# A change to a kernel

A Trainium2 kernel in raw Bass for eight cores. Each change is traced through the code before it is run; then its result is given, and at the end why.

## The inputs

From the reference program:

~~~python
D_MODEL = 1024
BATCH = 1
SEQ = 512
DEPTH = 1
CONV_WIDTH = D_MODEL
CONV_K = 3
N_HEADS = 8
HEAD_DIM = D_MODEL // (2 * N_HEADS)
V_DIM = 2 * HEAD_DIM
ATTN_QK = N_HEADS * 2 * HEAD_DIM
ATTN_V = N_HEADS * V_DIM
ROT_DIM = HEAD_DIM // 4
ROPE_THETA = 500000.0
Q_BLOCK = 128
N_KEYS = 128
N_EXPERTS = N_KEYS * N_KEYS
PK_HEADS = 8
PK_DIM = 256
PK_HALF = PK_DIM // 2
PK_TOPK = 16
PEER_CHUNK = 128
ALPHA = (2 * DEPTH) ** 0.25
BETA = (8 * DEPTH) ** -0.25
LN_EPS = 1e-5
IN_WIDTHS = (CONV_WIDTH, CONV_WIDTH, CONV_WIDTH, ATTN_QK, ATTN_QK, ATTN_V, 2 * D_MODEL)
kernel_name = "hybrid_conv_diffattn_peer_deepnorm"
_drawn_inputs = setup_inputs
def setup_inputs(seed: int = 0) -> dict:
    key = jax.random.key(seed)
    ks = jax.random.split(key, 24)
    f32 = jnp.float32
    D = D_MODEL
    sd = D ** -0.5
    nrm = lambda k, shape, s: jax.random.normal(k, shape, f32) * s
    x = jax.random.normal(ks[0], (BATCH, SEQ, D), f32)
    offs = jax.random.randint(ks[1], (BATCH, 1), 0, 4096, dtype=jnp.int32)
    positions = offs + jnp.arange(SEQ, dtype=jnp.int32)[None, :]
    w_in = jnp.concatenate([
        nrm(ks[2], (DEPTH, D, 3 * CONV_WIDTH + 2 * ATTN_QK), sd),
        nrm(ks[3], (DEPTH, D, ATTN_V), sd * BETA),
        nrm(ks[4], (DEPTH, D, 2 * D), sd)], axis=-1)
    return {
        "x": x,
        "positions": positions,
        "w_in": w_in,
        "conv_w": nrm(ks[5], (DEPTH, CONV_K, CONV_WIDTH), CONV_K ** -0.5),
        "conv_b": nrm(ks[6], (DEPTH, CONV_WIDTH), 0.02),
        "gate_b": nrm(ks[7], (DEPTH, 2 * D), 0.1),
        "lambda_q1": nrm(ks[8], (DEPTH, HEAD_DIM), 0.1),
        "lambda_k1": nrm(ks[9], (DEPTH, HEAD_DIM), 0.1),
        "lambda_q2": nrm(ks[10], (DEPTH, HEAD_DIM), 0.1),
        "lambda_k2": nrm(ks[11], (DEPTH, HEAD_DIM), 0.1),
        "subln_g": 1.0 + nrm(ks[12], (DEPTH, V_DIM), 0.02),
        "w_conv_out": nrm(ks[13], (DEPTH, CONV_WIDTH, D), CONV_WIDTH ** -0.5),
        "w_attn_out": nrm(ks[14], (DEPTH, ATTN_V, D), ATTN_V ** -0.5),
        "w_o": nrm(ks[15], (DEPTH, D, D), sd * BETA),
        "ln1_g": 1.0 + nrm(ks[16], (DEPTH, D), 0.02),
        "ln1_b": nrm(ks[17], (DEPTH, D), 0.02),
        "w_pq": nrm(ks[18], (DEPTH, D, PK_HEADS * PK_DIM), sd),
        "sub_keys": nrm(ks[19], (DEPTH, PK_HEADS, 2, N_KEYS, PK_HALF), PK_HALF ** -0.5),
        "u_tab": nrm(ks[20], (DEPTH, N_EXPERTS, D), sd),
        "v_tab": nrm(ks[21], (DEPTH, N_EXPERTS, D), BETA),
        "ln2_g": 1.0 + nrm(ks[22], (DEPTH, D), 0.02),
        "ln2_b": nrm(ks[23], (DEPTH, D), 0.02),
    }
def setup_inputs(seed=0):
    import zlib
    import numpy as np
    out = dict(_drawn_inputs(seed))
    spreads = {}
    factors = {'conv_b': 2.79,
     'lambda_k1': 4.868,
     'lambda_q2': 5.317,
     'subln_g': 3.32,
     'ln2_g': 2.826,
     'ln2_b': 2.909}
    for name, (base, spread) in spreads.items():
        noise = np.random.default_rng([zlib.crc32(name.encode()), seed]).standard_normal(out[name].shape)
        drawn = base * np.exp(spread * noise) if base else spread * noise
        out[name] = __import__('jax').numpy.asarray(drawn.astype(out[name].dtype))
    for name, factor in factors.items():
        out[name] = (out[name] * factor).astype(out[name].dtype)
    return out
~~~

## The kernel

This version passes the check below. Parts that the changes do not touch are left out, as marked.

~~~python
import math
from contextlib import ExitStack
import concourse.bass as bass
import numpy as np
from concourse import mybir
F32 = mybir.dt.float32
F32R = mybir.dt.float32r
I32 = mybir.dt.int32
U32 = mybir.dt.uint32
ACT = mybir.ActivationFunctionType
ALU = mybir.AluOpType
AX = mybir.AxisListType
CORES = 8
P = 128
D = 1024
T = 512
OWN = T // CORES
HALO = 2
TILE = 32
DT = D // P
TT = T // P
HALF = D // 2
HEADS = 8
PAIRS = HEADS // 2
HD = 64
CONV_K = 3
ALPHA = 2 ** 0.25
LAM_INIT = 0.8 - 0.6 * math.exp(0.0)
LN_EPS = 1e-5
SCALE = HD ** -0.5
ROT_DIM = HD // 4
HALF_ROT = ROT_DIM // 2
ROPE_THETA = 500000.0
NEG = -3.0e38
PK_HEADS = 8
FOLDS = PK_HEADS // 2
N_KEYS = 128
TOPK = 16
GROUP = 8
IN_FLIGHT = 8
SLOTS = 24
PAIR_SLOTS = SLOTS // 2
CONV_PARTS = [[f"{name}{c}" for c in range(2 * part, 2 * part + 2) for name in "hc"] for part in range(4)]
ORDER = (["k0"] + ["x"] * TT + ["k1", "k2", "k3"] + ["q"] * DT + ["k4", "k5"] + ["b"] * DT + ["k6", "k7"] + CONV_PARTS[0] + CONV_PARTS[1]
         + ["x_rows"] * TT + CONV_PARTS[2] + CONV_PARTS[3] + ["conv_gate"] * DT + ["attn_gate"] * DT + [f"v{h}" for h in range(HEADS)]
         + ["conv_out"] * DT + ["attn_out"] * DT + ["w_o"] * DT + ["pq01"] * DT + ["pq23"] * DT)
PANELS = len(ORDER)
FIRST = {name: ORDER.index(name) for name in ORDER}
KEY_SLOTS = 6
EARLY = 1 + TT + 1
WO_CHUNKS = (0, 1, 4, 5, 2, 3, 6, 7)
DONE = {name: PANELS - ORDER[::-1].index(name) for name in ORDER}
DONE["k0"] = DONE["x"]
BLOCKS = ["q", "k4", "k5", "b", "h", "c", "conv_gate", "attn_gate", "o",
          "conv_out", "attn_out0", "attn_out1", "w_o", "pq0", "pq1", "pq2", "pq3", "ln2_gain", "ln2_shift"]
TURNS = ["q", "probs0", "probs1", "halo_sums", "probs2", "probs3", "z", "halo", "b", "y", "merged0", "merged1", "moments1", "x1",
         "pq0", "pq1", "pq2", "pq3", "moments2"]
def row(ap, at):
    return ap[:, at:at + 1].rearrange("p a n -> p (a n)")
class Chain:
    def __init__(self, engine, sem):
        self.engine, self.sem, self.n = engine, sem, 0
    def do(self, instruction):
        self.n += 1
        instruction.then_inc(self.sem, 1)
        return self.n
    def after(self, n):
        self.engine.wait_ge(self.sem, n)
    def step(self, instruction):
        self.after(self.do(instruction))
class Banks:
    def __init__(self, ctx, nc, name, order):
        self.order = order
        self.banks = ctx.enter_context(nc.psum_tensor(name, [P, 2, 512], F32))
        self.read = [ctx.enter_context(nc.semaphore(f"{name}_read{b}")) for b in range(2)]
    def __getitem__(self, name):
        return self.banks[:, self.order.index(name) % 2]
    def reading(self, name):
        return self.read[self.order.index(name) % 2]
    def wait_free(self, pe, name):
        if self.order.index(name) >= 2:
            pe.wait_ge(self.reading(name), self.order.index(name) // 2)
        return self[name]
    def wait_read(self, engine, name):
        engine.wait_ge(self.reading(name), self.order.index(name) // 2 + 1)
def tiles(nc, ctx, *named, side="left"):
    return [ctx.enter_context(nc.sbuf_tensor(name, shape, dtype, side=side)) for name, shape, dtype in named]
def sems(nc, ctx, names):
    return [ctx.enter_context(nc.semaphore(n)) for n in names.split()]
class Ring:
    def __init__(self, nc, ctx, panels):
        self.nc, self.panels = nc, panels
        self.rows, = tiles(nc, ctx, ("ring", [P, SLOTS, D], F32))
        self.loaded = [ctx.enter_context(nc.semaphore(f"panels_loaded{s}")) for s in range(PAIR_SLOTS)]
        self.early = [ctx.enter_context(nc.semaphore(f"panel{n}_loaded")) for n in range(EARLY)]
        self.used = ctx.enter_context(nc.semaphore("panels_used"))
    def load(self, sp, pair):
        s = pair % PAIR_SLOTS
        if 2 * pair < EARLY:
            for n in range(2):
                sp.dma_start(self.rows[:, 2 * s + n], self.panels[pair][:, n]).then_inc(self.early[2 * pair + n], 16)
            return
        if pair >= PAIR_SLOTS:
            sp.wait_ge(self.used, 2 * (pair - PAIR_SLOTS) + 2)
        sp.dma_start(self.rows[:, 2 * s:2 * s + 2], self.panels[pair]).then_inc(self.loaded[s], 16)
    def panel(self, engine, n):
        if n < EARLY:
            engine.wait_ge(self.early[n], 16)
        else:
            slot, loads = n % SLOTS, n // SLOTS + 1
            engine.wait_ge(self.loaded[slot // 2], 16 * (loads - 1 if slot < EARLY else loads))
        return self.rows[:, n % SLOTS]
    def folded(self, pe, out, left, first, release=True, columns=slice(0, HALF), chunks=range(DT), begin=True):
        for c in chunks:
            panel = self.panel(pe, first + c)
            for half in range(2):
                last = self.nc.tensor.matmul(out[OWN * half:OWN * half + OWN], left(c),
                                             panel[:, HALF * half + columns.start:HALF * half + columns.stop],
                                             start=(begin and c == 0), stop=(c == DT - 1))
            if release:
                last.then_inc(self.used, 1)
        return last
class FoldedNorm:
    def __init__(self, nc, ctx, name, place):
        self.nc = nc
        self.gain, self.shift, self.stats, self.own, self.spread, self.root, self.eps = tiles(
            nc, place, (f"{name}_gain", [P, HALF], F32), (f"{name}_shift", [P, HALF], F32), (f"{name}_stats", [P, 2, 6], F32),
            (f"{name}_own", [P, 2], F32), (f"{name}_spread", [P, 2], F32), (f"{name}_root", [P, 2], F32),
            (f"{name}_eps", [P, 1], F32), side="right")
        self.loaded, self.repeated, self.kept, self.moments_ready, self.exchanged, self.var_ready, self.root_ready = sems(
            nc, ctx, f"{name}_loaded {name}_repeated {name}_kept {name}_moments_ready {name}_exchanged {name}_var_ready "
            f"{name}_root_ready")
    def load(self, queue, rows, gain, shift):
        for n, source in enumerate((gain, shift)):
            queue.dma_start(rows[2 * n:2 * n + 2], source.rearrange("o (h n) -> (o h) n", h=2)).then_inc(self.loaded, 16)
    def repeat(self, pe, rows, choose, banks):
        pe.wait_ge(self.loaded, 32)
        for n in range(2):
            self.nc.tensor.matmul(banks[n], choose[:, n], rows, start=True, stop=True).then_inc(self.repeated, 1)
    def keep(self, act, banks):
        for n, to in enumerate((self.gain, self.shift)):
            act.wait_ge(self.repeated, n + 1)
            self.nc.scalar.activation(to[:], banks[n], ACT.Copy).then_inc(self.kept, 1)
    def begin(self, chain):
        chain.step(self.nc.vector.memset(self.eps[:], LN_EPS))
    def moments(self, chain, z, written=()):
        for part in range(2):
            if written:
                chain.after(written[part])
            seen = chain.do(self.nc.vector.bn_stats(self.stats[:, part],
                                                    z[:, HALF // 2 * part:HALF // 2 * part + HALF // 2]))
        chain.after(seen)
        self.nc.vector.bn_aggr(self.own[:], self.stats[:].rearrange("p a n -> p (a n)")).then_inc(self.moments_ready, 1)
    def exchange(self, pe, average, out):
        pe.wait_ge(self.moments_ready, 1)
        self.nc.tensor.matmul(out, average[:], self.own[:], start=True, stop=True).then_inc(self.exchanged, 1)
    def take_root(self, act):
        act.wait_ge(self.var_ready, 1)
        self.nc.scalar.activation(self.root[:, 0:1], self.spread[:, 1:2], ACT.Sqrt, bias=self.eps[:]) \
            .then_inc(self.root_ready, 1)
    def normalize(self, dve, chain, z, averages, read, done, parts=1):
        v_, spread, mean, variance = self.nc.vector, self.spread, averages[:, 0:1], averages[:, 1:2]
        dve.wait_ge(self.kept, 2)
        dve.wait_ge(self.exchanged, 1)
        chain.step(v_.tensor_tensor(spread[:, 0:1], self.own[:, 0:1], mean, ALU.subtract))
        v_.scalar_tensor_tensor(spread[:, 1:2], spread[:, 0:1], spread[:, 0:1], variance, ALU.mult, ALU.add) \
            .then_inc(self.var_ready, 1)
        v_.scalar_tensor_tensor(z, z, mean, self.gain[:], ALU.subtract, ALU.mult).then_inc(read[0], 1)
        dve.wait_ge(*read)
        dve.wait_ge(self.root_ready, 1)
        chain.step(v_.reciprocal(self.root[:, 1:2], self.root[:, 0:1]))
        for part in range(parts):
            at = slice(HALF // parts * part, HALF // parts * part + HALF // parts)
            v_.scalar_tensor_tensor(z[:, at], z[:, at], self.root[:, 1:2], self.shift[:, at], ALU.mult, ALU.add) \
                .then_inc(done, 1)
class Shared:
    def __init__(self, nc, ctx, a):
        self.ring = Ring(nc, ctx, a["panels"])
        self.identity, self.average, self.choose, self.x1 = tiles(
            nc, ctx, ("identity", [P, P], F32), ("average", [P, P], F32), ("choose", [4, 2, P], F32), ("x1", [P, HALF], F32))
        self.proj = Banks(ctx, nc, "proj", BLOCKS)
        self.turn = Banks(ctx, nc, "turn", TURNS)
        self.scores = ctx.enter_context(nc.psum_tensor("scores", [P, 4, 512], F32))
        self.turned, self.x1_ready, self.ax_done = sems(nc, ctx, "turned x1_ready ax_done")
    def turn_rows(self, nc, pe, name, rows, count=4):
        out = self.turn.wait_free(pe, name)
        for j in range(count):
            last = nc.tensor.transpose(out[:, P * j:P * j + P], rows(j), self.identity[:])
        last.then_inc(self.turned, 1)
    def wait_turned(self, engine, name):
        groups = [x for x in TURNS if x != "halo_sums" and not x.startswith("moments")]
        engine.wait_ge(self.turned, groups.index(name) + 1)
        return self.turn[name]
class Mixers:
    MAGIC = 1.5 * 2.0 ** 23
    FULL = 2 * math.pi
    FULL_1, FULL_2 = 6.28125, float(np.float32(FULL - 6.28125))
    FULL_3 = FULL - FULL_1 - FULL_2
    HALF_TURN = float(np.nextafter(np.float32(math.pi), np.float32(0)))
    ANGLES = T + HALF_ROT
    def __init__(self, nc, ctx, a, shared):
        self.nc, self.a, self.shared = nc, a, shared
        (self.own, self.halo, self.halo_tile, self.h_rows, self.z_rows, self.b_rows, self.zT, self.halo_rows, self.conv_w,
         self.conv_b, self.o_stat, self.lam, self.freq, self.freq_row, self.own_position) = tiles(
            nc, ctx, ("own", [P, DT, OWN], F32), ("halo", [P, DT, HALO], F32), ("halo_tile", [P, DT, TILE], F32),
            ("h_rows", [P, HALF], F32), ("z_rows", [P, HALF], F32), ("b_rows", [P, HALF], F32), ("zT", [P, DT, HALO + OWN], F32),
            ("halo_rows", [P, HALF], F32), ("conv_w", [P, CONV_K, DT], F32),
            ("conv_b", [P, DT], F32), ("o_stat", [P, 3, PAIRS], F32), ("lam", [P, 8], F32), ("freq", [P, 2], F32),
            ("freq_row", [P, HALF_ROT], F32), ("own_position", [P, 2], F32))
        self.ones, self.gate_rows = tiles(nc, ctx, ("ones", [1, P], F32), ("gate_rows", [4, HALF], F32))
        with ExitStack() as first:
            self.x_hi, self.x_lo, self.wk_hi, self.wk_lo = tiles(
                nc, first, ("x_hi", [P, DT, T], F32R), ("x_lo", [P, DT, T], F32R), ("wk_hi", [P, 2, D], F32R),
                ("wk_lo", [P, 2, D], F32R))
        with ExitStack() as second:
            self.rows_hi, self.rows_lo, self.aT_hi, self.aT_lo = tiles(
                nc, second, ("rows_hi", [P, TT, D], F32R), ("rows_lo", [P, TT, D], F32R),
                ("aT_hi", [P, TT, HEADS * OWN], F32R), ("aT_lo", [P, TT, HEADS * OWN], F32R))
        with ExitStack() as first:
            (self.mask, self.trig, self.kT, self.k_partner, self.q_rows, self.q_rot, self.qT, self.scores_in, self.a_rows,
             self.stat) = tiles(
                nc, first, ("mask", [P, T], F32), ("trig", [P, 2, self.ANGLES], F32), ("kT", [P, KEY_SLOTS, T], F32),
                ("k_partner", [P, T], F32), ("q_rows", [P, 2 * PAIRS, HD], F32),
                ("q_rot", [P, 4, 2 * PAIRS, HALF_ROT], F32), ("qT", [P, 2, PAIRS, P], F32),
                ("scores_in", [P, 2, 2, T], F32), ("a_rows", [P, 2, T], F32), ("stat", [P, 2, 10], F32), side="right")
        with ExitStack() as second:
            (self.axT, self.conv, self.conv_T, self.gate, self.o_rows, self.subln, self.yT, self.mergedT) = tiles(
                nc, second, ("axT", [P, DT, T], F32), ("conv", [P, DT, OWN], F32), ("conv_T", [P, DT, OWN], F32), ("gate", [P, 2, HALF], F32),
                ("o_rows", [P, PAIRS, P], F32),
                ("subln", [P, P], F32), ("yT", [P, PAIRS, P], F32), ("mergedT", [P, 4, P], F32), side="right")
            self.norm = FoldedNorm(nc, ctx, "ln1", second)
        self.norm_rows = self.z_rows[0:4]
        self.branch, self.squares = self.h_rows, self.conv[:].rearrange("p a n -> p (a n)").rearrange("p (a n) -> p a n", n=P)
        self.lam_row = self.a_rows[0:1, 0, 0:4 * HD]
        self.position, self.position_row = self.kT[0:1, 0].bitcast(I32), self.k_partner[0:1]
        self.angle, self.part = (self.scores_in[:, n].rearrange("p a n -> p (a n)")[:, 0:self.ANGLES] for n in range(2))
        (self.tables_loaded, self.position_loaded, self.position_cast, self.rows_spread, self.lam_loaded, self.own_loaded, self.identity_loaded, self.mask_loaded, self.conv_loaded, self.gate_rows_loaded,
         self.subln_loaded, self.x1_loaded, self.wk_hi_taken, self.wk_lo_taken, self.x_hi_taken, self.x_lo_taken, self.early_read,
         self.rows_hi_taken, self.rows_lo_taken, self.tables_ready, self.sin_ready, self.lam_ready, self.lam_exp,
         self.k_ready, self.q_ready, self.qT_clear, self.scored, self.scores_read, self.bias_ready, self.exp_done,
         self.diff_ready, self.aT_hi_ready, self.halo_clear, self.halo_tiled, self.halo_summed, self.c_moved, self.halo_ready, self.z_ready, self.conv_ready, self.axT_ready,
         self.o_sums, self.o_root, self.y_ready, self.attn_out_done, self.merged_ready, self.steps) = sems(
            nc, ctx, "tables_loaded position_loaded position_cast rows_spread lam_loaded own_loaded identity_loaded mask_loaded conv_loaded gate_rows_loaded "
            "subln_loaded x1_loaded wk_hi_taken wk_lo_taken x_hi_taken x_lo_taken early_read "
            "rows_hi_taken rows_lo_taken tables_ready sin_ready lam_ready lam_exp "
            "k_ready q_ready qT_clear scored scores_read bias_ready exp_done "
            "diff_ready aT_hi_ready halo_clear halo_tiled halo_summed c_moved halo_ready z_ready conv_ready axT_ready "
            "o_sums o_root y_ready attn_out_done merged_ready mixer_steps")
    def sync(self, sp, load_keys):
        a, ring = self.a, self.shared.ring
        def own_columns():
            sp.dma_start(self.own[:], a["own_columns"]).then_inc(self.own_loaded, 16)
        def softmax_own():
            sp.dma_start(self.shared.identity[:], a["identity"]).then_inc(self.identity_loaded, 16)
            sp.dma_start(self.mask[:], a["mask"]).then_inc(self.mask_loaded, 16)
        def conv_own():
            sp.dma_start(self.halo[:], a["halo_columns"]).then_inc(self.conv_loaded, 16)
            sp.dma_start(self.conv_w[:], a["conv_w_columns"]).then_inc(self.conv_loaded, 16)
            sp.dma_start(self.conv_b[:], a["conv_b_columns"]).then_inc(self.conv_loaded, 16)
        def residual():
            sp.dma_start(self.shared.average[:], a["average"]).then_inc(self.x1_loaded, 16)
            sp.dma_start(self.shared.x1[:], a["own_rows"]).then_inc(self.x1_loaded, 16)
            self.shared.wait_turned(sp, "z")
            self.norm.load(sp, self.norm_rows, a["ln1_g"], a["ln1_b"])
        others = {FIRST["q"] // 2: own_columns, FIRST["b"] // 2: softmax_own,
                  FIRST["h0"] // 2: conv_own, FIRST["attn_out"] // 2: residual, FIRST["w_o"] // 2: lambda: load_keys(sp)}
        for pair in range(PANELS // 2):
            if pair in others:
                others[pair]()
            ring.load(sp, pair)
    def key_bank(self, head):
        return self.shared.proj[f"k{head}"] if head in (4, 5) else self.shared.scores[:, head % 6]
# ... lines 273 to 289 left out
    def tensor(self, pe):
        nc, shared = self.nc, self.shared
        ring, proj, turn, scores = shared.ring, shared.proj, shared.turn, shared.scores
        def spread_rows():
            pe.wait_ge(self.position_cast, 1)
            nc.tensor.matmul(turn["probs0"], self.ones[:], self.position_row, start=True, stop=True).then_inc(self.rows_spread, 1)
            pe.wait_ge(self.lam_loaded, 64)
            nc.tensor.matmul(turn["q"][:, 0:4 * HD], self.ones[:], self.lam_row, start=True, stop=True) \
                .then_inc(self.rows_spread, 1)
        def turn_queries():
            pe.wait_ge(self.q_ready, 1)
            pe.wait_ge(self.lam_ready, 1)
            pe.wait_ge(self.identity_loaded, 16)
            shared.turn_rows(nc, pe, "q", lambda j: self.q_rows[:, 2 * j:2 * j + 2].rearrange("p a n -> p (a n)"))
# ... lines 304 to 328 left out
        def own_block(name, left, biased=False):
            ring.folded(pe, proj[name] if biased else proj.wait_free(pe, name), left, FIRST[name], begin=not biased)
        def bias(branch, name):
            pe.wait_ge(self.gate_rows_loaded, 32)
            nc.tensor.matmul(proj.wait_free(pe, name), shared.choose[:, branch], self.gate_rows[:], start=True, stop=False)
        def keep_clock(out, operand, count):
            for _ in range(count):
                nc.tensor.matmul(out[:, 0:2 * P], operand[:, 0:P], operand, start=True, stop=True)
# ... lines 337 to 359 left out
        def score(pair):
            shared.turn.wait_read(pe, "q")
            pe.wait_ge(self.k_ready, 8 if pair >= 2 else 2 * pair + 2)
            if pair >= 2:
                pe.wait_ge(self.scores_read, 2 * pair - 2)
            for component in range(2):
                for parity in range(2):
                    head = 2 * pair + parity
                    half, j = head // PAIRS, head % PAIRS
                    last = nc.tensor.matmul(
                        scores[OWN * parity:OWN * parity + OWN, 2 * (pair % 2) + component],
                        self.qT[:, component, j, OWN * half:OWN * half + OWN], self.kT[:, head % KEY_SLOTS], start=True, stop=True)
            last.then_inc(self.scored, 1)
        def turn_probs(pair):
            pe.wait_ge(self.diff_ready, pair + 1)
            shared.turn_rows(nc, pe, f"probs{pair}", lambda j: self.a_rows[:, pair % 2, P * j:P * j + P])
        def own_tokens(c):
            return self.own[:, c]
# ... lines 378 to 440 left out
        ring.folded(pe, out, lambda c: self.conv_T[:, c], FIRST["conv_out"], chunks=range(6, DT))
        def attn_out(part, chunks):
            return ring.folded(pe, proj[f"attn_out{part}"][:, 0:2 * P],
                               lambda c: self.yT[:, c // 2, OWN * (c % 2):OWN * (c % 2) + OWN], FIRST["attn_out"],
                               release=(part == 1), columns=slice(2 * P * part, 2 * P * part + 2 * P), chunks=chunks)
        def turn_merged(part):
            pe.wait_ge(self.merged_ready, part + 1)
            shared.turn_rows(nc, pe, f"merged{part}", lambda j: self.branch[:, P * (2 * part + j):P * (2 * part + j) + P],
                             count=2)
        def w_o(chunks):
            ring.folded(pe, proj["w_o"], lambda n: self.mergedT[:, WO_CHUNKS[n] % 4, OWN * (WO_CHUNKS[n] // 4):
                                                                OWN * (WO_CHUNKS[n] // 4) + OWN],
                        FIRST["w_o"], chunks=chunks)
# ... lines 454 to 458 left out
        turn_merged(0)
        attn_out(1, range(5, DT))
        shared.turn.wait_read(pe, "merged0")
        proj.wait_free(pe, "w_o")
        w_o(range(2))
        turn_merged(1)
        w_o(range(2, 4))
        shared.turn.wait_read(pe, "merged1")
        w_o(range(4, DT))
        pe.wait_ge(self.x1_loaded, 32)
        merged = self.mergedT[:, 0:2].rearrange("p a n -> p (a n)")
        self.norm.repeat(pe, self.norm_rows, shared.choose, [scores[:, 2], scores[:, 3]])
        keep_clock(scores[:, 0], merged, 1)
        self.norm.exchange(pe, shared.average, shared.turn.wait_free(pe, "moments1")[:, 0:2])
        keep_clock(scores[:, 0], merged, 5)
    def scalar(self, act):
        nc, shared = self.nc, self.shared
        ring, proj, turn = shared.ring, shared.proj, shared.turn
        def wk_high(head):
            panel = ring.panel(act, FIRST[f"k{head}"])
            if head >= 2:
                act.wait_ge(ring.used, DONE[f"k{head - 2}"])
            nc.scalar.activation(self.wk_hi[:, head % 2], panel, ACT.Copy).then_inc(self.wk_hi_taken, 1)
        def product_out(name, to, done, function=ACT.Copy):
            act.wait_ge(*done)
            nc.scalar.activation(to, proj[name], function).then_inc(proj.reading(name), 1)
        def turned_out(name, to):
            bank = shared.wait_turned(act, name)
            nc.scalar.activation(to, bank.rearrange("p (j n) -> p j n", j=4), ACT.Copy).then_inc(turn.reading(name), 1)
        def exponentials(pair):
            s = pair % 2
            act.wait_ge(self.bias_ready, pair + 1)
            for component in range(2):
                nc.scalar.activation(self.scores_in[:, s, component], self.scores_in[:, s, component], ACT.Exp,
                                     bias=self.stat[:, s, 2 + component:3 + component], scale=SCALE,
                                     accum_out=self.stat[:, s, 4 + component:5 + component]).then_inc(self.exp_done, 1)
        def probs_high(pair):
            bank = shared.wait_turned(act, f"probs{pair}")
            nc.scalar.activation(self.aT_hi[:, :, P * pair:P * pair + P], bank.rearrange("p (j n) -> p j n", j=TT),
                                 ACT.Copy).then_inc(self.aT_hi_ready, 1)
        def rows_high(n):
            panel = ring.panel(act, FIRST["x_rows"] + n)
            nc.scalar.activation(self.rows_hi[:, n], panel, ACT.Copy).then_inc(self.rows_hi_taken, 1)
        act.dma_start(self.position, self.a["positions"]).then_inc(self.position_loaded, 16)
        for n, name in enumerate(("lambda_q1", "lambda_k1", "lambda_q2", "lambda_k2")):
            act.dma_start(self.lam_row[:, HD * n:HD * n + HD], self.a[name]).then_inc(self.lam_loaded, 16)
        wk_high(0)
        for n in range(TT):
            nc.scalar.activation(self.x_hi[:, 2 * n:2 * n + 2].rearrange("p a n -> p (a n)"),
                                 ring.panel(act, FIRST["x"] + n), ACT.Copy).then_inc(self.x_hi_taken, 1)
        for head in range(1, 4):
            wk_high(head)
# ... lines 511 to 516 left out
        product_out("q", self.q_rows[:].rearrange("p a n -> p (a n)"), (ring.used, DONE["q"]))
        bank = shared.wait_turned(act, "q")
        act.wait_ge(self.qT_clear, 1)
        for component in range(2):
            rows = slice(HD * component, HD * component + HD)
            last = nc.scalar.activation(self.qT[rows, component], bank[rows].rearrange("p (j n) -> p j n", j=PAIRS),
                                        ACT.Copy)
        last.then_inc(turn.reading("q"), 1)
        wk_high(6)
        act.wait_ge(self.lam_ready, 1)
# ... lines 527 to 538 left out
        product_out("h", self.h_rows[:], (ring.used, DONE["c7"]))
        nc.scalar.activation(self.halo_rows[0:2 * TILE], turn["halo_sums"][2 * TILE:4 * TILE], ACT.Copy).then_inc(self.c_moved, 1)
        probs_high(2)
        probs_high(3)
        act.dma_start(self.subln[:], self.a["subln_g"].broadcast_to([P, P])).then_inc(self.subln_loaded, 16)
        product_out("conv_gate", self.gate[:, 0], (ring.used, DONE["conv_gate"]), ACT.Sigmoid)
        bank = shared.wait_turned(act, "z")
        nc.scalar.activation(self.zT[:, :, HALO:], bank.rearrange("p (c n) -> p c n", c=DT), ACT.Copy) \
            .then_inc(turn.reading("z"), 1)
        product_out("attn_gate", self.gate[:, 1], (ring.used, DONE["attn_gate"]), ACT.Sigmoid)
        for c in range(DT):
            act.wait_ge(shared.ax_done, c + 1)
            nc.scalar.activation(self.axT[:, c], shared.scores[:, c % 4], ACT.Copy).then_inc(self.axT_ready, 1)
            if c == 4:
                bank = shared.wait_turned(act, "halo").rearrange("p (j t n) -> p j t n", j=4, t=P // TILE)
                nc.scalar.activation(self.zT[:, :, 0:HALO].rearrange("p (j a) n -> p j a n", a=2), bank[:, :, 0:2, 0:HALO],
                                     ACT.Copy).then_inc(turn.reading("halo"), 1)
        product_out("o", self.o_rows[:].rearrange("p a n -> p (a n)"), (ring.used, DONE["v7"]))
        act.wait_ge(self.o_sums, 1)
# ... lines 558 to 560 left out
        for part in range(2):
            bank = shared.wait_turned(act, f"merged{part}")[:, 0:2 * P]
            nc.scalar.activation(self.mergedT[:, 2 * part:2 * part + 2], bank.rearrange("p (j n) -> p j n", j=2),
                                 ACT.Copy).then_inc(turn.reading(f"merged{part}"), 1)
        self.norm.keep(act, [shared.scores[:, 2], shared.scores[:, 3]])
        self.norm.take_root(act)
    def vector(self, dve):
        nc, shared = self.nc, self.shared
        ring, proj, turn, x1 = shared.ring, shared.proj, shared.turn, shared.x1
# ... lines 570 to 572 left out
        trig, part, angle, lam = self.trig, self.part, self.angle, self.lam
        def reduced(function, quarter):
            to = trig[:, function]
            step(v_.tensor_scalar(part, angle, 1 / self.FULL, quarter, ALU.mult, ALU.add))
            step(v_.tensor_scalar(part, part, self.MAGIC, None, ALU.add))
            step(v_.tensor_scalar(part, part, -self.MAGIC, None, ALU.add))
            step(v_.scalar_tensor_tensor(to, part, -self.FULL_1, angle, ALU.mult, ALU.add))
            step(v_.scalar_tensor_tensor(to, part, -self.FULL_2, to, ALU.mult, ALU.add))
            step(v_.scalar_tensor_tensor(to, part, -self.FULL_3, to, ALU.mult, ALU.add))
            if quarter:
                step(v_.tensor_scalar(to, to, quarter * self.FULL, None, ALU.add))
            return v_.tensor_scalar(to, to, self.HALF_TURN, -self.HALF_TURN, ALU.min, ALU.max)
# ... lines 585 to 622 left out
        def rotate_queries():
            proj.wait_read(dve, "q")
            first, second = self.q_rows[:, :, 0:HALF_ROT], self.q_rows[:, :, HALF_ROT:ROT_DIM]
            cos, sin = (trig[:, n, None, T:].broadcast_to([P, 2 * PAIRS, HALF_ROT]) for n in range(2))
            for n, (rows, by) in enumerate(((first, cos), (second, sin), (second, cos), (first, sin))):
                last = chain.do(v_.tensor_tensor(self.q_rot[:, n], rows, by, ALU.mult))
            chain.after(last)
            v_.tensor_tensor(first, self.q_rot[:, 0], self.q_rot[:, 1], ALU.subtract)
            v_.tensor_tensor(second, self.q_rot[:, 2], self.q_rot[:, 3], ALU.add).then_inc(self.q_ready, 1)
# ... lines 632 to 653 left out
        def probs_low(pair):
            dve.wait_ge(self.aT_hi_ready, pair + 1)
            at = (slice(None), slice(None), slice(P * pair, P * pair + P))
            v_.tensor_tensor(self.aT_lo[at], turn[f"probs{pair}"].rearrange("p (j n) -> p j n", j=TT),
                             self.aT_hi[at].bitcast(F32), ALU.subtract).then_inc(turn.reading(f"probs{pair}"), 1)
        dve.wait_ge(self.sin_ready, 1)
        for head in range(2):
# ... lines 661 to 696 left out
        dve.wait_ge(ring.used, DONE["c7"])
        v_.tensor_tensor(self.z_rows[:], proj["c"], self.h_rows[:], ALU.mult).then_inc(proj.reading("c"), 1)
        proj.wait_read(dve, "c")
        dve.sem_inc(self.z_ready, 1)
        dve.wait_ge(self.c_moved, 1)
        moved = self.halo_rows[0:2 * TILE]
        v_.tensor_tensor(moved, turn["halo_sums"][0:2 * TILE], moved, ALU.mult).then_inc(turn.reading("halo_sums"), 1)
        turn.wait_read(dve, "halo_sums")
        dve.sem_inc(self.halo_ready, 1)
# ... lines 706 to 708 left out
        turn.wait_read(dve, "z")
        def over_tokens(columns):
            return columns[:, :, None].broadcast_to([P, DT, OWN])
        conv, conv_T, zT = self.conv, self.conv_T, self.zT
# ... lines 713 to 715 left out
        for n in (1, 0):
            step(v_.tensor_tensor(conv[:], zT[:, :, n:n + OWN], over_tokens(self.conv_w[:, n]), ALU.mult))
            step(v_.tensor_tensor(conv_T[:], conv_T[:], conv[:], ALU.add))
        bank = shared.wait_turned(dve, "b").rearrange("p (j a n) -> p j a n", j=4, a=2)
        for half in range(2):
            chunk = conv_T[:, 4 * half:4 * half + 4]
            last = v_.tensor_tensor(chunk, chunk, bank[:, :, half], ALU.mult)
        last.then_inc(turn.reading("b"), 1)
        turn.wait_read(dve, "b")
        dve.sem_inc(self.conv_ready, 1)
# ... lines 726 to 739 left out
        gated = self.gate[:, 0]
        v_.tensor_tensor(gated, proj["conv_out"], gated, ALU.mult).then_inc(proj.reading("conv_out"), 1)
        proj.wait_read(dve, "conv_out")
        for part in range(2):
            name, at = f"attn_out{part}", slice(2 * P * part, 2 * P * part + 2 * P)
            dve.wait_ge(*((ring.used, DONE["attn_out"]) if part else (self.attn_out_done, 1)))
            v_.tensor_tensor(self.branch[:, at], proj[name][:, 0:2 * P], self.gate[:, 1, at], ALU.mult) \
                .then_inc(proj.reading(name), 1)
            proj.wait_read(dve, name)
            v_.tensor_tensor(self.branch[:, at], self.branch[:, at], gated[:, at], ALU.add).then_inc(self.merged_ready, 1)
        dve.wait_ge(self.x1_loaded, 32)
        dve.wait_ge(ring.used, DONE["w_o"])
        v_.scalar_tensor_tensor(x1[:], x1[:], ALPHA, proj["w_o"], ALU.mult, ALU.add).then_inc(proj.reading("w_o"), 1)
        proj.wait_read(dve, "w_o")
        self.norm.moments(chain, x1[:])
        self.norm.normalize(dve, chain, x1[:], turn["moments1"][:, 0:2],
                            (turn.reading("moments1"), TURNS.index("moments1") // 2 + 1), shared.x1_ready)
class Peer:
    def __init__(self, nc, ctx, a, shared, out):
        self.nc, self.a, self.shared, self.out = nc, a, shared, out
        (self.keys, self.stack, self.count16, self.x1T, self.x1_both, self.q_rows, self.qT, self.s, self.s_rest, self.best,
         self.best_at, self.best_at_f, self.first_pair, self.pair, self.pair_rest, self.top, self.top_at, self.key_at, self.number,
         self.one_hot, self.picks, self.expert, self.below, self.shares, self.share_sums, self.dots, self.weight,
         self.diagonal) = tiles(
            nc, ctx, ("sub_keys", [P, 2 * PK_HEADS, N_KEYS], F32), ("stack", [P, OWN], F32), ("count16", [P, TOPK], F32),
            ("x1T", [P, DT, 2, OWN], F32), ("x1_both", [P, D], F32), ("pq_rows", [P, 2, 2 * P], F32),
            ("pqT", [P, 2, 2, P], F32), ("s", [P, FOLDS, 2, N_KEYS], F32), ("s_rest", [P, 2, N_KEYS], F32),
            ("best", [P, 2, TOPK], F32), ("best_at", [P, 2, TOPK], U32), ("best_at_f", [P, 2, TOPK], F32),
            ("first_pair", [P, GROUP * GROUP], F32), ("pair", [P, TOPK * TOPK], F32), ("pair_rest", [P, TOPK * TOPK], F32), ("top", [P, FOLDS, TOPK], F32),
            ("top_at", [P, 2, GROUP], U32), ("key_at", [P, 2, GROUP], U32), ("number", [P, 2, GROUP], F32),
            ("one_hot", [P, 2, GROUP, TOPK], F32), ("picks", [P, 2, GROUP], F32), ("expert", [P, FOLDS, TOPK], U32),
            ("below", [P, FOLDS, TOPK], F32), ("shares", [P, FOLDS, TOPK], F32), ("share_sums", [P, 2, FOLDS], F32),
            ("dots", [P, FOLDS, TOPK], F32), ("weight", [P, FOLDS, TOPK], F32), ("diagonal", [P, 2, TOPK, OWN], F32))
        self.norm = FoldedNorm(nc, ctx, "ln2", ctx)
        self.norm_rows, = tiles(nc, ctx, ("norm_rows", [4, HALF], F32), side="right")
        self.gathered = [ctx.enter_context(nc.semaphore(f"gathered{n}")) for n in range(SLOTS)]
        (self.keys_loaded, self.stack_loaded, self.pq_done, self.x1T_half, self.x1T_copied, self.x1_copied, self.x1_both_ready, self.q_scored,
         self.s_ready, self.picked, self.top_ready, self.shares_done, self.dotted, self.gelu_done, self.weight_ready,
         self.added, self.first_summed, self.normed, self.stored, self.steps) = sems(
            nc, ctx, "keys_loaded stack_loaded pq_done x1T_half x1T_copied x1_copied x1_both_ready q_scored "
            "s_ready picked top_ready shares_done dotted gelu_done weight_ready added first_summed normed stored peer_steps")
        self.order = [(fold, table, k) for fold in range(FOLDS) for table in range(2) for k in range(TOPK)]
        self.sums = [shared.scores[:, part, 0:HALF // 2] for part in range(2)]
    def row(self, engine, fold, table, k):
        n = self.order.index((fold, table, k))
        engine.wait_ge(self.gathered[n % SLOTS], 16 * (n // SLOTS) + 16)
        return self.shared.ring.rows[:, self.slot(n)]
    def slot(self, n):
        return (PANELS + n) % SLOTS
    def scored(self, fold):
        return self.shared.scores[:, 2 + fold % 2, 0:2 * N_KEYS].rearrange("p (j n) -> p j n", j=2)
    def load_keys(self, sp):
        a = self.a
        sp.wait_ge(self.shared.ax_done, DT)
        sp.dma_start(self.keys[:], a["sub_keys_columns"]).then_inc(self.keys_loaded, 16)
        sp.dma_start(self.count16[:], a["count16"].broadcast_to([P, TOPK])).then_inc(self.stack_loaded, 16)
        sp.dma_start(self.stack[:], a["stack"]).then_inc(self.stack_loaded, 16)
    def sync(self, sp):
        a, shared = self.a, self.shared
        sp.wait_ge(shared.x1_ready, 1)
        self.norm.load(sp, self.norm_rows, a["ln2_g"], a["ln2_b"])
        self.store(sp, 0)
        sp.wait_ge(self.stored, 32)
    def store(self, queue, part):
        at = slice(HALF // 2 * part, HALF // 2 * part + HALF // 2)
        queue.wait_ge(self.normed, part + 1)
        queue.dma_start(self.out[:, at], self.shared.x1[:, at]).then_inc(self.stored, 16)
    def pool(self, pool):
        for n, (fold, table, k) in enumerate(self.order):
            if n < SLOTS:
                last_panel = PANELS - SLOTS + n
                if last_panel < FIRST["pq01"]:
                    pool.wait_ge(self.shared.ring.used, last_panel + 1)
                else:
                    pool.wait_ge(self.pq_done, 2 if last_panel < FIRST["pq23"] else 4)
            else:
                before_fold, before_table, before_k = self.order[n - SLOTS]
# ... lines 817 to 823 left out
                self.shared.ring.rows[:, self.slot(n)], None, self.a[("u_tab", "v_tab")[table]][0],
                bass.IndirectOffsetOnAxis(ap=self.expert[:, fold, k:k + 1], axis=0)).then_inc(self.gathered[n % SLOTS], 16)
    def tensor(self, pe):
        nc, shared = self.nc, self.shared
        ring, proj, turn, scores = shared.ring, shared.proj, shared.turn, shared.scores
        def queries(fold):
            at = 2 * P * (fold % 2)
            out = proj.wait_free(pe, f"pq{fold}")[:, 0:2 * P]
            for half in range(2):
                if fold == 0:
                    pe.wait_ge(*((turn.reading("x1"), TURNS.index("x1") // 2 + 1) if half else (self.x1T_half, 1)))
                last = ring.folded(pe, out, lambda c: self.x1T[:, c, 0], FIRST[("pq01", "pq23")[fold // 2]], release=False,
                                   columns=slice(at, at + 2 * P), chunks=range(DT // 2 * half, DT // 2 * half + DT // 2))
            last.then_inc(self.pq_done, 1)
        def score(fold):
            proj.wait_read(pe, f"pq{fold}")
            shared.turn_rows(nc, pe, f"pq{fold}", lambda j: self.q_rows[:, fold % 2, P * j:P * j + P], count=2)
            shared.turn.wait_read(pe, f"pq{fold}")
            if fold == 2:
                pe.wait_ge(self.picked, TOPK // GROUP)
            elif fold == 3:
                pe.wait_ge(self.s_ready, 1)
            for key in range(2):
                for side in range(2):
                    last = nc.tensor.matmul(
                        scores[OWN * side:OWN * side + OWN, 2 + fold % 2, N_KEYS * key:N_KEYS * key + N_KEYS],
                        self.qT[:, fold % 2, key, OWN * side:OWN * side + OWN], self.keys[:, 2 * (2 * fold + key) + side],
                        start=True, stop=True)
            last.then_inc(self.q_scored, 1)
        pe.wait_ge(shared.x1_ready, 1)
        shared.turn_rows(nc, pe, "x1", lambda j: shared.x1[:, P * j:P * j + P])
        queries(0)
        pe.wait_ge(self.keys_loaded, 16)
        score(0)
        pe.wait_ge(self.x1T_copied, 1)
        for c in range(DT):
            last = nc.tensor.transpose(scores[:, c // 4, P * (c % 4):P * (c % 4) + P],
                                       self.x1T[:, c].rearrange("p a n -> p (a n)"), shared.identity[:])
        last.then_inc(self.x1_copied, 1)
        queries(1)
        queries(2)
        score(1)
        queries(3)
        score(2)
        score(3)
        self.norm.repeat(pe, self.norm_rows[:], shared.choose, [proj.wait_free(pe, name) for name in ("ln2_gain", "ln2_shift")])
        pe.wait_ge(self.x1_both_ready, 2)
        for fold in range(FOLDS):
            pe.wait_ge(self.weight_ready, fold + 1)
# ... lines 873 to 875 left out
                    for half in range(2):
                        first = HALF * half + HALF // 2 * part
                        last = nc.tensor.matmul(self.sums[part][OWN * half:OWN * half + OWN], self.diagonal[:, fold % 2, k],
                                                rows[:, first:first + HALF // 2], start=(fold == 0 and k == 0),
                                                stop=(fold == FOLDS - 1 and k == TOPK - 1))
                    if part == 0 and fold == FOLDS - 1 and k == TOPK - 1:
                        last.then_inc(self.first_summed, 1)
                last.then_inc(self.added, 1)
        self.norm.exchange(pe, shared.average, shared.turn.wait_free(pe, "moments2")[:, 0:2])
    def scalar(self, act):
        nc, shared = self.nc, self.shared
        proj, turn = shared.proj, shared.turn
        bank = shared.wait_turned(act, "x1").rearrange("p (j a n) -> p j a n", j=4, a=2)
        nc.scalar.activation(self.x1T[:, 0:4, 0], bank[:, :, 0], ACT.Copy).then_inc(self.x1T_half, 1)
        nc.scalar.activation(self.x1T[:, 4:8, 0], bank[:, :, 1], ACT.Copy).then_inc(turn.reading("x1"), 1)
        for fold in range(FOLDS):
            name = f"pq{fold}"
            act.wait_ge(self.pq_done, fold + 1)
            if fold >= 2:
                shared.wait_turned(act, f"pq{fold - 2}")
            nc.scalar.activation(self.q_rows[:, fold % 2], proj[name][:, 0:2 * P], ACT.Copy).then_inc(proj.reading(name), 1)
            bank = shared.wait_turned(act, name)
            if fold >= 2:
                act.wait_ge(self.q_scored, fold - 1)
            nc.scalar.activation(self.qT[:, fold % 2], bank[:, 0:2 * P].rearrange("p (j n) -> p j n", j=2), ACT.Copy) \
                .then_inc(turn.reading(name), 1)
            if fold:
                act.wait_ge(self.q_scored, fold + 1)
                nc.scalar.activation(self.s[:, fold], self.scored(fold), ACT.Copy).then_inc(self.s_ready, 1)
            if fold == 0:
                act.wait_ge(self.x1_copied, 1)
                for n in range(2):
                    nc.scalar.activation(self.x1_both[:, HALF * n:HALF * n + HALF], shared.scores[:, n], ACT.Copy) \
                        .then_inc(self.x1_both_ready, 1)
        self.norm.keep(act, [proj[name] for name in ("ln2_gain", "ln2_shift")])
        def share(fold):
            act.wait_ge(self.top_ready, fold + 1)
            nc.scalar.activation(self.shares[:, fold], self.below[:, fold], ACT.Exp,
                                 accum_out=self.share_sums[:, 0, fold:fold + 1]).then_inc(self.shares_done, 1)
        share(0)
        for fold in range(FOLDS):
            if fold + 1 < FOLDS:
                share(fold + 1)
            act.wait_ge(self.dotted, TOPK * (fold + 1))
            nc.scalar.activation(self.weight[:, fold], self.dots[:, fold], ACT.Gelu).then_inc(self.gelu_done, 1)
        self.norm.take_root(act)
        self.store(act, 1)
    def vector(self, dve):
        nc, shared = self.nc, self.shared
        v_ = nc.vector
        chain = Chain(dve, self.steps)
        step, do, after = chain.step, chain.do, chain.after
        x1 = shared.x1
        shared.turn.wait_read(dve, "x1")
        v_.tensor_copy(self.x1T[:, :, 1], self.x1T[:, :, 0]).then_inc(self.x1T_copied, 1)
        self.norm.begin(chain)
        dve.wait_ge(self.stack_loaded, 32)
        s, rest, best, at, at_f = self.s, self.s_rest, self.best, self.best_at, self.best_at_f
        def pick(fold, group):
# ... lines 935 to 972 left out
        def pick_fold(fold):
            dve.wait_ge(*((self.s_ready, fold) if fold else (self.q_scored, 1)))
            for group in range(TOPK // GROUP):
                pick(fold, group)
            v_.tensor_tensor(self.below[:, fold], self.top[:, fold], self.top[:, fold, 0:1].broadcast_to([P, TOPK]),
                             ALU.subtract).then_inc(self.top_ready, 1)
# ... lines 979 to 1002 left out
        for part in range(2):
# ... lines 1004 to 1011 left out
        shared = Shared(nc, whole, a)
# ... lines 1013 to 1016 left out
        def _(sp):
            mixers.sync(sp, peer.load_keys)
            peer.sync(sp)
        @block.gpsimd
        def _(pool):
            mixers.pool(pool)
            peer.pool(pool)
        @block.tensor
        def _(pe):
            mixers.tensor(pe)
            peer.tensor(pe)
        @block.scalar
        def _(act):
            mixers.scalar(act)
            peer.scalar(act)
        @block.vector
        def _(dve):
            mixers.vector(dve)
            peer.vector(dve)
def folded(rows):
    return np.ascontiguousarray(rows.reshape(OWN, 2, HALF).transpose(1, 0, 2).reshape(P, HALF))
def columns(v):
    v = v.reshape(*v.shape[:-1], -1, P)
    return np.ascontiguousarray(np.moveaxis(v, -1, 0))
def laid_out(i):
    at = {name: D * n for n, name in enumerate(("h", "b", "c", "q", "k", "v", "conv_gate", "attn_gate"))}
# ... lines 1043 to 1047 left out
    def head_panel(first, head):
        w = w_in[:, first + P * head:first + P * head + P]
        return w.reshape(DT, P, P).transpose(1, 0, 2).reshape(P, D)
# ... lines 1051 to 1074 left out
    shared = {n: i[n] for n in kept} | {
# ... lines 1076 to 1082 left out
        "average": np.tile(np.eye(OWN, dtype=np.float32) / 2, (2, 2)),
        "stack": np.tile(np.eye(OWN, dtype=np.float32), (2, 1)),
# ... lines 1085 to 1088 left out
    before = np.concatenate([np.zeros((HALO, D), x.dtype), x])
    own = []
    for core in range(CORES):
# ... lines 1092 to 1095 left out
        own.append({
# ... lines 1097 to 1099 left out
            "own_position": np.tile(i["positions"][0, first:first + OWN], 2)[:, None],
            "mask": np.tile(np.where(seen, 0.0, NEG).astype(np.float32), (2, 1)),
        })
    return shared, own
def kernel(**inputs):
# ... lines 1105 to 1107 left out
    shared, own = laid_out({n: np.asarray(v) for n, v in inputs.items()})
    a = {n: nc.dram_tensor(f"in_{n}", v.shape, mybir.dt.from_np(v.dtype), kind="ExternalInput").ap()
         for n, v in (shared | own[0]).items()}
    out = nc.dram_tensor("out", (P, HALF), F32, kind="ExternalOutput").ap()
# ... lines 1112 to 1118 left out
~~~

## The check

Each version is built for the chip and then run in the instruction-level simulator with its race detector on. The run must end, and the outputs must be finite and agree with the reference within bounds. A version can fail by a data race, a semaphore race, a deadlock, NaN or inf, wrong values, a read of memory that it has not written, or a refusal by the build. The simulator fills memory that was never written with NaN and refuses most reads of bytes that still belong to an earlier tile.

## Change 1, to the kernel above

~~~diff
--- before.py
+++ after.py
@@ -49,6 +49,7 @@
 KEY_SLOTS = 6
 EARLY = 1 + TT + 1
 WO_CHUNKS = (0, 1, 4, 5, 2, 3, 6, 7)
+X1_HALVES = (WO_CHUNKS[:DT // 2], WO_CHUNKS[DT // 2:])
 DONE = {name: PANELS - ORDER[::-1].index(name) for name in ORDER}
 DONE["k0"] = DONE["x"]
 BLOCKS = ["q", "k4", "k5", "b", "h", "c", "conv_gate", "attn_gate", "o",
@@ -468,9 +469,8 @@
         pe.wait_ge(self.x1_loaded, 32)
         merged = self.mergedT[:, 0:2].rearrange("p a n -> p (a n)")
         self.norm.repeat(pe, self.norm_rows, shared.choose, [scores[:, 2], scores[:, 3]])
-        keep_clock(scores[:, 0], merged, 1)
         self.norm.exchange(pe, shared.average, shared.turn.wait_free(pe, "moments1")[:, 0:2])
-        keep_clock(scores[:, 0], merged, 5)
+        keep_clock(scores[:, 0], merged, 2)
     def scalar(self, act):
         nc, shared = self.nc, self.shared
         ring, proj, turn = shared.ring, shared.proj, shared.turn
@@ -753,7 +753,7 @@
         proj.wait_read(dve, "w_o")
         self.norm.moments(chain, x1[:])
         self.norm.normalize(dve, chain, x1[:], turn["moments1"][:, 0:2],
-                            (turn.reading("moments1"), TURNS.index("moments1") // 2 + 1), shared.x1_ready)
+                            (turn.reading("moments1"), TURNS.index("moments1") // 2 + 1), shared.x1_ready, parts=2)
 class Peer:
     def __init__(self, nc, ctx, a, shared, out):
         self.nc, self.a, self.shared, self.out = nc, a, shared, out
@@ -773,10 +773,10 @@
         self.norm = FoldedNorm(nc, ctx, "ln2", ctx)
         self.norm_rows, = tiles(nc, ctx, ("norm_rows", [4, HALF], F32), side="right")
         self.gathered = [ctx.enter_context(nc.semaphore(f"gathered{n}")) for n in range(SLOTS)]
-        (self.keys_loaded, self.stack_loaded, self.pq_done, self.x1T_half, self.x1T_copied, self.x1_copied, self.x1_both_ready, self.q_scored,
+        (self.keys_loaded, self.stack_loaded, self.pq_done, self.x1_half_turned, self.x1T_half, self.x1T_copied, self.x1_copied, self.x1_both_ready, self.q_scored,
          self.s_ready, self.picked, self.top_ready, self.shares_done, self.dotted, self.gelu_done, self.weight_ready,
          self.added, self.first_summed, self.normed, self.stored, self.steps) = sems(
-            nc, ctx, "keys_loaded stack_loaded pq_done x1T_half x1T_copied x1_copied x1_both_ready q_scored "
+            nc, ctx, "keys_loaded stack_loaded pq_done x1_half_turned x1T_half x1T_copied x1_copied x1_both_ready q_scored "
             "s_ready picked top_ready shares_done dotted gelu_done weight_ready added first_summed normed stored peer_steps")
         self.order = [(fold, table, k) for fold in range(FOLDS) for table in range(2) for k in range(TOPK)]
         self.sums = [shared.scores[:, part, 0:HALF // 2] for part in range(2)]
@@ -796,7 +796,7 @@
         sp.dma_start(self.stack[:], a["stack"]).then_inc(self.stack_loaded, 16)
     def sync(self, sp):
         a, shared = self.a, self.shared
-        sp.wait_ge(shared.x1_ready, 1)
+        sp.wait_ge(shared.x1_ready, 2)
         self.norm.load(sp, self.norm_rows, a["ln2_g"], a["ln2_b"])
         self.store(sp, 0)
         sp.wait_ge(self.stored, 32)
@@ -833,7 +833,7 @@
                 if fold == 0:
                     pe.wait_ge(*((turn.reading("x1"), TURNS.index("x1") // 2 + 1) if half else (self.x1T_half, 1)))
                 last = ring.folded(pe, out, lambda c: self.x1T[:, c, 0], FIRST[("pq01", "pq23")[fold // 2]], release=False,
-                                   columns=slice(at, at + 2 * P), chunks=range(DT // 2 * half, DT // 2 * half + DT // 2))
+                                   columns=slice(at, at + 2 * P), chunks=X1_HALVES[half])
             last.then_inc(self.pq_done, 1)
         def score(fold):
             proj.wait_read(pe, f"pq{fold}")
@@ -850,8 +850,13 @@
                         self.qT[:, fold % 2, key, OWN * side:OWN * side + OWN], self.keys[:, 2 * (2 * fold + key) + side],
                         start=True, stop=True)
             last.then_inc(self.q_scored, 1)
-        pe.wait_ge(shared.x1_ready, 1)
-        shared.turn_rows(nc, pe, "x1", lambda j: shared.x1[:, P * j:P * j + P])
+        halves = (scores[:, 1], shared.turn.wait_free(pe, "x1"))
+        for part, turned in enumerate((self.x1_half_turned, shared.turned)):
+            pe.wait_ge(shared.x1_ready, part + 1)
+            for j in range(2):
+                at = 2 * P * part + P * j
+                last = nc.tensor.transpose(halves[part][:, P * j:P * j + P], shared.x1[:, at:at + P], shared.identity[:])
+            last.then_inc(turned, 1)
         queries(0)
         pe.wait_ge(self.keys_loaded, 16)
         score(0)
@@ -885,9 +890,13 @@
     def scalar(self, act):
         nc, shared = self.nc, self.shared
         proj, turn = shared.proj, shared.turn
-        bank = shared.wait_turned(act, "x1").rearrange("p (j a n) -> p j a n", j=4, a=2)
-        nc.scalar.activation(self.x1T[:, 0:4, 0], bank[:, :, 0], ACT.Copy).then_inc(self.x1T_half, 1)
-        nc.scalar.activation(self.x1T[:, 4:8, 0], bank[:, :, 1], ACT.Copy).then_inc(turn.reading("x1"), 1)
+        x1T = self.x1T[:].rearrange("p (a j) c n -> p a j c n", a=2)
+        def half_out(part, bank):
+            return nc.scalar.activation(x1T[:, :, 2 * part:2 * part + 2, 0],
+                                        bank[:, 0:2 * P].rearrange("p (j a n) -> p a j n", j=2, a=2), ACT.Copy)
+        act.wait_ge(self.x1_half_turned, 1)
+        half_out(0, shared.scores[:, 1]).then_inc(self.x1T_half, 1)
+        half_out(1, shared.wait_turned(act, "x1")).then_inc(turn.reading("x1"), 1)
         for fold in range(FOLDS):
             name = f"pq{fold}"
             act.wait_ge(self.pq_done, fold + 1)
~~~

### Trace

1. The diff, hunk by hunk.
 - a) New constant `X1_HALVES`, cut from `WO_CHUNKS`: (0,1,4,5) and (2,3,6,7).
 - b) The end of `Mixers.tensor`: the single `keep_clock` between `repeat` and `exchange` goes, and five after `exchange` become two. They write `scores[:, 0]` and read `mergedT[:, 0:2]`.
 - c) The ln1 `normalize` gets `parts=2`: `x1_ready` counts to 2, with writes to `x1[:, 0:256]` and then `x1[:, 256:512]`.
 - d) A new semaphore, `x1_half_turned`.
 - e) `Peer.sync` waits for `x1_ready` 2.
 - f) `queries` takes its chunks from `X1_HALVES[half]`.
 - g) PE turns x1 in two halves: part 0 into `scores[:, 1]`, part 1 into the turn bank "x1".
 - h) ACT copies each half into `x1T` with a permuted view.

2. Hunk d. In both the tuple and the string, the new name stands between `pq_done` and `x1T_half`, so the names still pair up. Semaphore total: Ring 12+6+1=19, Banks 4, Shared 3, two norms 14, Mixers 46, gathered 24, Peer 22. That gives 132 of the 256 the Trainium skill's overview page states. No tile is added, so no space sum is needed.

3. Hunk c. With `parts=2`, `HALF // parts` is 256. Part 0 writes z[:, 0:256] and increments `x1_ready` to 1; part 1 writes z[:, 256:512] and brings it to 2. Both read `self.root[:, 1:2]`, made by a `chain.step` reciprocal that is waited for, and the gain product is waited for by `dve.wait_ge(*read)` with value 12//2+1 = 7. Could a wait for 1 be met by part 1's increment? The two are on one engine, and the Trainium skill's TensorE page gives VectorE a strict FIFO queue, so part 0 increments first.

4. The printed waiters on `x1_ready` are PE, now 1 then 2, and SP, now 2. SP's wait protects the ln2 rows; part 1 still reads `shift[:, 256:512]` after the count 1, and 2, which is what e) writes, covers that read too. Nothing loads before part 1 ends.

5. Hunk g, part 0. PE waits for 1, then reads x1[:, 0:128] and x1[:, 128:256], while DVE may still be writing x1[:, 256:512]. The bytes are disjoint. Part 1 waits for 2 and reads x1[:, 256:384] and x1[:, 384:512]. All 512 columns are turned once.

6. Is `scores[:, 1]` free when part 0 writes it? Its last earlier printed use is the `axT` read for c=5 by ACT (`shared.scores[:, c % 4]`). PE has since passed `shared.turn.wait_read(pe, "merged1")`, whose increment ACT issues after the whole axT loop; ACT is FIFO, so that read is over. `norm.repeat` and `keep` use banks 2 and 3, `keep_clock` bank 0. At part 0's time DVE touches no scores bank: its normalization reads turn bank 0 (moments1, index 12), and part 1 of the transposes goes to turn bank 1 (x1, index 13). There is no bank conflict.

7. `shared.turn.wait_free(pe, "x1")` runs while the tuple is built, so before both halves: it waits for the reading semaphore of bank 1 at 13//2 = 6. The bank 1 users before are probs0, halo_sums, probs3, halo, y, merged1: six reads. It is met without anything PE does later.

8. `turned` counting: `turn_rows` used to add one for "x1"; now the part 1 transpose adds one to `shared.turned`, and part 0 adds to `x1_half_turned` instead. `wait_turned` targets for x1 and pq0..pq3 therefore keep their values. `last.then_inc` sits on the second transpose of each pair, and PE matmuls complete in program order by the TensorE page, so both blocks have landed.

9. Hunk h, layout. x1 partition 64a+t holds column 512a+n. Transposing block j gives 128 rows of columns and output columns (a, t), so its chunk is 4a+j. Part 0 holds j=0,1: chunks 0,4,1,5; part 1 holds j=2,3: chunks 2,6,3,7. The target view `"p (a j) c n -> p a j c n"` with a=2 is [128,2,4,2,64]; `[:, :, 2*part:2*part+2, 0]` gives [128,2,2,64] over chunks 4a+2part+j. The source `"p (j a n) -> p a j n"` on 256 columns has j=2, a=2, n=64: the same shape. For a=1, j=0, part 1: source column 64, target chunk 6, which is block 2's upper half. This is right.
 ACT may read PSUM, and three free dims are used, as within the 4-D operand layout.

10. Hunk f. Half 0 of fold 0 waits for `x1T_half` and uses 0,1,4,5, exactly what `half_out(0)` wrote. Half 1 waits for turn reading 7 and uses 2,3,6,7, written by `half_out(1)`. `folded` sets `start` at c==0, the first chunk, and `stop` at c==7, the last. The two output halves of 64 partitions are in different quadrants, so each start clears only its own bits. The panel is `first + c` with left `x1T[:, c, 0]`, so the reordering keeps the pairing. With `release=False` no ring count moves, and waits on `loaded` in the order 0,1,4,5,2,3,6,7 depend on no later PE step.

11. Is bank 1 overwritten too soon? The x1_both transposes write `scores[:, c // 4]`, bank 1 from c=4. PE passed `x1T_half` 1 in `queries(0)`, which ends the ACT read. The later `sums` come after `x1_both_ready` 2.

12. Could ACT's earlier write of `x1T` hit Mixers bytes still in use? It can now precede DVE's part 1. `x1T` is a left-side tile; part 1 reads x1, which is in Shared, and `root` and `shift`, which are right-side tiles. With Shared near 100 KiB and Mixers' standing left tiles near 16 KiB, x1T would end near 128 KiB from the start of Shared even behind them, while ln1's tiles sit about 35 KiB below the right end. The exact stack order is in left-out lines; on these sizes there is no overlap. PE's `keep_clock` reads of `mergedT` precede the transposes on PE.

13. DVE's `tensor_copy` of `x1T[:, :, 1]` waits only for `turn.reading("x1")`. That is incremented by `half_out(1)`, which follows `half_out(0)` on ACT's strict FIFO; both halves are written.

14. Hunk b. The removed `keep_clock` matmuls carried no wait or increment, and nothing reads their result; `exchange` has its own `moments_ready` wait. No order is lost.

15. Deadlock: DVE part 0 → PE → ACT half 0, then DVE part 1 → PE → ACT half 1 → PE queries → DVE. DVE part 1 waits for nothing after part 0. No cycle.

16. Nothing found fails. The riskiest new access is part 0 written into `scores[:, 1]`; it is closed before by `shared.turn.wait_read(pe, "merged1")` and after by the `x1T_half` wait. The forecast is a pass, with a small remainder for the left-out lines.

Verdict before the run: it passes the check (chance of passing: 92 in 100).

### Result

The version passed the check.

## Why change 1 passed

A near version failed with a data race:

~~~text
PsumBankConflict: PSUM bank conflict (core 0): Activation READ(turn) and the earlier PE WRITE(turn) both use PSUM bank 3, partitions 0-31, and nothing orders them: the earlier instruction is PE instruction #814 and engine Activation is only synchronized with PE instructions through #812.
Prior Instruction I-2099 :  PE Matmult out=[dt.float32@turn_set+896:[[1024, 128], [1, 128]]] in=[dt.float32@identity_set:[[128, 128], [1, 128]], dt.float32@x1_set+384:[[512, 128], [1, 128]]] start_tensor_calc=True stop_tensor_calc=True is_transpose=True tile_size=(128, 128) tile_position=(0, 0)  update:S[turned]++1
[cut]
~~~

From that version to this one:

~~~diff
--- before.py
+++ after.py
@@ -851,9 +851,10 @@
                         start=True, stop=True)
             last.then_inc(self.q_scored, 1)
-        out = shared.turn.wait_free(pe, "x1")
+        halves = (scores[:, 1], shared.turn.wait_free(pe, "x1"))
         for part, turned in enumerate((self.x1_half_turned, shared.turned)):
             pe.wait_ge(shared.x1_ready, part + 1)
-            for j in range(2 * part, 2 * part + 2):
-                last = nc.tensor.transpose(out[:, P * j:P * j + P], shared.x1[:, P * j:P * j + P], shared.identity[:])
+            for j in range(2):
+                at = 2 * P * part + P * j
+                last = nc.tensor.transpose(halves[part][:, P * j:P * j + P], shared.x1[:, at:at + P], shared.identity[:])
             last.then_inc(turned, 1)
         queries(0)
@@ -890,10 +891,11 @@
         nc, shared = self.nc, self.shared
         proj, turn = shared.proj, shared.turn
-        bank = turn["x1"].rearrange("p (j a n) -> p a j n", j=4, a=2)
         x1T = self.x1T[:].rearrange("p (a j) c n -> p a j c n", a=2)
+        def half_out(part, bank):
+            return nc.scalar.activation(x1T[:, :, 2 * part:2 * part + 2, 0],
+                                        bank[:, 0:2 * P].rearrange("p (j a n) -> p a j n", j=2, a=2), ACT.Copy)
         act.wait_ge(self.x1_half_turned, 1)
-        nc.scalar.activation(x1T[:, :, 0:2, 0], bank[:, :, 0:2], ACT.Copy).then_inc(self.x1T_half, 1)
-        shared.wait_turned(act, "x1")
-        nc.scalar.activation(x1T[:, :, 2:4, 0], bank[:, :, 2:4], ACT.Copy).then_inc(turn.reading("x1"), 1)
+        half_out(0, shared.scores[:, 1]).then_inc(self.x1T_half, 1)
+        half_out(1, shared.wait_turned(act, "x1")).then_inc(turn.reading("x1"), 1)
         for fold in range(FOLDS):
             name = f"pq{fold}"
~~~

The riskiest point is ACT copying the first half of x1 out of PSUM while PE goes on to transpose the second half. `x1_half_turned` lets ACT start after the first pair only, so the second pair is unordered with that read. What keeps it right is `halves = (scores[:, 1], shared.turn.wait_free(pe, "x1"))`: the halves lie in different PSUM banks.

The near version put all four blocks in one bank, through `out[:, P * j:P * j + P]`, and ACT read `bank[:, :, 0:2]` of it after `x1_half_turned`. The message names that pair: an Activation read of `turn` and PE's transpose I-2099 at `turn_set+896`, which increments `turned`. Element 896 is bank 1 of `turn` (512) plus 384, the fourth block; ACT was synchronized with PE only through #812, the transpose is #814. The columns differ, but the bank and partitions are the same. The deciding rule is the PSUM page's, and the message agrees: two engines may not use one bank and quadrant at once, whatever the columns.

`scores[:, 1]` is free by then, since PE has passed `shared.turn.wait_read(pe, "merged1")`, which ACT increments after its axT reads, and the later x1_both transposes follow PE's `x1T_half` wait. A chip run of either version: not run.

The trace in hindsight. The forecast was right. Steps 6 and 11 decided it: the halves use different banks, and `scores[:, 1]` is free before and after.

Step 2 miscounts: "Peer 22" should be 21 (the three lines of its tuple hold 9, 7 and 5 names), so the total is 131, not 132; it is still well below 256, and the conclusion stands.

To carry over. When a PSUM read on one engine is released after only part of another engine's writes, check that the remaining writes go to a different bank or quadrant, or wait for that read; disjoint columns of one bank are not enough.
